# A change to a kernel

A Trainium2 kernel in Tile. Each change is traced through the code before it is run; then its result is given, and at the end why.

## The inputs

From the reference program:

~~~python
D_MODEL = 2048
BATCH = 1
SEQ = 256
DEPTH = 4
N_MIXERS = 4
N_SSD = (DEPTH + 3) // 4
N_FOX = (DEPTH + 2) // 4
N_MLA = (DEPTH + 1) // 4
N_S5 = DEPTH // 4
ALPHA = (2.0 * DEPTH) ** 0.25
BETA = (8.0 * DEPTH) ** -0.25
LN_EPS = 1e-5
RMS_EPS = 1e-6
Q_BLOCK = 128
SSD_EXPAND = 2
SSD_D_INNER = SSD_EXPAND * D_MODEL
SSD_HEADDIM = 64
SSD_HEADS = SSD_D_INNER // SSD_HEADDIM
SSD_GROUPS = 8
SSD_STATE = 128
SSD_CONV = 4
SSD_CHUNK = 128
SSD_CONV_DIM = SSD_D_INNER + 2 * SSD_GROUPS * SSD_STATE
SSD_IN_DIM = SSD_D_INNER + SSD_CONV_DIM + SSD_HEADS
DT_PROJ_SCALE = 0.1
FOX_HEADS = 16
FOX_HEAD_DIM = D_MODEL // FOX_HEADS
FOX_WIDTH = FOX_HEADS * FOX_HEAD_DIM
FOX_IN_DIM = 4 * FOX_WIDTH + FOX_HEADS
FGATE_PROJ_SCALE = 0.1
MLA_HEADS = 16
MLA_Q_RANK = 512
MLA_KV_RANK = 512
MLA_NOPE = 128
MLA_ROPE = 64
MLA_V = 128
MLA_WIDTH = MLA_HEADS * MLA_V
MLA_IN_DIM = MLA_Q_RANK + MLA_KV_RANK + MLA_ROPE + MLA_WIDTH
ROPE_BASE = 10000.0
S5_WIDTH = D_MODEL
S5_GROUP = 16
~~~

The reference program's inputs, by name, type and shape:

~~~text
x: float32 [1, 256, 2048]
positions: int32 [1, 256]
ln_g: float32 [4, 2048]
ln_b: float32 [4, 2048]
ssd_w_in: float32 [1, 2048, 10304]
ssd_conv_w: float32 [1, 4, 6144]
ssd_conv_b: float32 [1, 6144]
ssd_dt_bias: float32 [1, 64]
ssd_a_log: float32 [1, 64]
ssd_d: float32 [1, 64]
ssd_norm_w: float32 [1, 4096]
ssd_w_out: float32 [1, 4096, 2048]
fox_w_in: float32 [1, 2048, 8208]
fox_f_bias: float32 [1, 16]
fox_w_out: float32 [1, 2048, 2048]
mla_w_in: float32 [1, 2048, 3136]
mla_q_norm: float32 [1, 512]
mla_kv_norm: float32 [1, 512]
mla_w_q_up: float32 [1, 512, 3072]
mla_w_kv_up: float32 [1, 512, 4096]
mla_w_out: float32 [1, 2048, 2048]
s5_w_in: float32 [1, 2048, 4096]
s5_lambda_re: float32 [1, 128, 64]
s5_lambda_im: float32 [1, 128, 64]
s5_log_step: float32 [1, 128]
s5_b_re: float32 [1, 128, 64, 16]
s5_b_im: float32 [1, 128, 64, 16]
s5_c_re: float32 [1, 128, 16, 64]
s5_c_im: float32 [1, 128, 16, 64]
s5_d: float32 [1, 2048]
s5_w_glu: float32 [1, 2048, 2048]
s5_b_glu: float32 [1, 2048]
s5_w_out: float32 [1, 2048, 2048]
~~~

## The kernel

This version passes the check below. Parts that the changes do not touch are left out, as marked.

~~~python
import heapq
import math
from contextlib import ExitStack
import numpy as np
import concourse.bass as bass
import concourse.tile as tile
from concourse import mybir
from concourse.masks import make_identity
F32 = mybir.dt.float32
F32R = mybir.dt.float32r
I32 = mybir.dt.int32
AF = mybir.ActivationFunctionType
ALU = mybir.AluOpType
AX = mybir.AxisListType
PSUM = bass.MemoryType.PSUM
P = 128
T = 256
D = 2048
KB = D // P
ALPHA = 8.0 ** 0.25
LN_EPS = 1e-5
RMS_EPS = 1e-6
BIG = 3.0e38
RSQRT_SEED = float(0x5F3759DF)
class Core:
    def __init__(self, tc, ctx, A):
        self.tc, self.nc, self.A = tc, tc.nc, A
        nc = self.nc
        pool = lambda name, bufs=1, **kw: ctx.enter_context(tc.tile_pool(name=name, bufs=bufs, **kw))
# ... lines 30 to 33 left out
        self.ps = pool("ps", 4, space=PSUM)
        self.dp = pool("dram", 1, space=bass.MemoryType.DRAM)
        self.ident = self.cp.tile([P, P], F32, name="ident")
# ... lines 37 to 41 left out
    def defer(self, n, fn, prio=0):
        self.seq += 1
        heapq.heappush(self.queue, (self.now + n, prio, self.seq, fn))
    def tick(self):
        self.now += 1
        while self.queue and self.queue[0][0] <= self.now:
            self.behind(heapq.heappop(self.queue)[3])
    def behind(self, fn):
        if self.last is None:
            return fn()
        with self.tc.issue_after(self.last):
            return fn()
    def hook(self):
        if self.hooks:
            self.hooks.pop(0)()
    def load_small(self):
        self.s5_in = self.cp.tile([P, 3, 64], F32, name="s5_in")
        for i, n in enumerate(("s5_lre", "s5_lim", "s5_ls")):
            self.nc.sync.dma_start(self.s5_in[:, i], self.A[n])
    def load_res(self, src):
        self.hres = self.cp.tile([P, 2, D], F32, tag="hres", name="hres")
        self.nc.sync.dma_start(self.hres, src.rearrange("(t p) d -> p t d", p=P))
    def store_res(self):
        self.res_d = self.dp.tile([T, D], F32, name="res_d")
        self.nc.sync.dma_start(self.res_d.rearrange("(t p) d -> p t d", p=P), self.hres)
    def causal(self, pool):
        m = pool.tile([P, 2, P], F32, name="mask")
        self.nc.gpsimd.memset(m, 0.0)
        self.nc.gpsimd.affine_select(m, m, [[0, 2], [-1, P]], ALU.is_ge, BIG, base=0, channel_multiplier=1)
        return m
    def raw(self, shape, name):
        return self.wp.tile(shape, F32, tag="raw", bufs=7, name=name)
    def half(self, src, i, n=2048, spare=None):
# ... lines 75 to 78 left out
        r = self.raw([P, n // 2], "raw")
        cols = [slice(p * (n // 2 // parts), (p + 1) * (n // 2 // parts)) for p in range(parts)]
        for p, c in enumerate(cols):
            if p:
                self.loads.pop(0)()
            nc.sync.dma_start(r[:, c], src[:, i * (n // 2) + c.start:i * (n // 2) + c.stop])
        if spare:
            if len(spare) == 1:
                (pool, t, b), = spare
                both = pool.tile([P, 2, n // 2], F32R, tag=t, bufs=b, name=f"w_{t}")
                hi, lo = both[:, 0], both[:, 1]
            else:
                hi, lo = (pool.tile([P, n // 2], F32R, tag=t, bufs=b, name=f"w_{t}") for pool, t, b in spare)
        else:
            hi, lo = (self.wp.tile([P, n // 2], F32R, tag=t, bufs=4, name=t) for t in ("whi", "wlo"))
        for c in cols:
            nc.scalar.copy(hi[:, c], r[:, c])
            nc.vector.tensor_tensor(lo[:, c], r[:, c], hi[:, c], op=ALU.subtract)
        return hi, lo
    def mm3(self, ps, s, m, first, last):
        mm = self.nc.tensor.matmul
        mm(ps, s[0], m[0], start=first, stop=False)
        mm(ps, s[0], m[1], start=False, stop=False)
        self.last = mm(ps, s[1], m[0], start=False, stop=last).ins
    def acc(self, name="acc"):
        return self.ps.tile([P, 512], F32, tag="acc", bufs=4, name=name)
    def aux(self, name="aux"):
        return self.ps.tile([P, 512], F32, tag="aux", bufs=4, name=name)
    def proj_T_steps(self, src, hT, ps, m=P, order=range(KB)):
        mm = self.nc.tensor.matmul
        for i in range(2):
            w = self.half(src, i, KB * m)
            for j in range(8):
                kb = 8 * i + j
                hi, lo = (x[:, j * m:(j + 1) * m] for x in w)
                mm(ps, hi, hT[2][order[kb]], start=kb == 0, stop=False)
                self.last = mm(ps[:, 0], lo, hT[0][order[kb]], start=False, stop=kb == KB - 1).ins
                if j == 7:
                    self.tick()
                yield
    def proj_T3(self, src, hT, ps):
        for i in range(2):
            w = self.half(src, i)
            for j in range(8):
                kb = 8 * i + j
                self.mm3(ps, [x[:, j * P:(j + 1) * P] for x in w], [x[kb] for x in hT[0:2]], kb == 0, kb == KB - 1)
            self.tick()
    def proj_T(self, src, hT, out, m=P, order=range(KB)):
        ps = self.acc("pT")[0:m].rearrange("p (n t) -> p n t", n=2)
        for _ in self.proj_T_steps(src, hT, ps, m, order):
            pass
        self.nc.vector.tensor_reduce(out, ps.rearrange("p n t -> p t n"), AX.X, ALU.add)
    def proj_tok(self, srcs, aT, n=512, before=None, tail=None, spare=None):
        ps = [self.acc("pt0"), self.acc("pt1")]
        N = 2 * len(srcs)
        h = 0
        hooked = bool(self.hooks)
        while h < N:
            last = tail is not None and h == N - 8
            m = 8 if last else 1
            if hooked and h == 0:
                m = 4 + len(spare or ())
                self.hooks = self.hooks(m)
            if before is not None:
                before(h - N + 8)
            ws = [self.half(srcs[(h + i) // 2], (h + i) % 2, 4 * n, spare[i - 4] if m > 1 and i > 3 else None) for i in range(m)]
            runs = [(i, t) for t in range(2) for i in range(m)] if m > 1 else [(0, None)]
            for r, (i, t) in enumerate(runs):
                if hooked:
                    self.hook()
                if last and r in tail:
                    tail[r](ps)
                for j in range(2):
                    for tt in range(2) if t is None else (t,):
# ... lines 153 to 155 left out
                        self.mm3(ps[tt][:, :n], a, w, kb == 0, kb == 2 * N - 1)
                if m == 1 or r % 2:
                    self.tick()
            h += m
        assert not hooked or not self.hooks
        return ps
    def proj_Tk(self, srcs, aT):
        ps = [self.acc("pk0"), self.acc("pk1")]
        mm = self.nc.tensor.matmul
        n = len(srcs)
        for q, src in enumerate(srcs):
            for i in range(2):
                w = self.half(src, i)
                for j in range(2):
                    kb = 4 * q + 2 * i + j
                    a = [x[kb] for x in aT[0:2]]
                    for c in range(4):
                        o = ps[c // 2][:, (c % 2) * T:(c % 2 + 1) * T]
                        ws = [x[:, j * 512 + c * P:j * 512 + (c + 1) * P] for x in w]
                        end = kb == 4 * n - 1 and c % 2 == 1
                        mm(o, ws[0], a[0], start=kb == 0 and c % 2 == 0, stop=False)
                        mm(o, ws[0], a[1], start=False, stop=False)
                        self.last = mm(o, ws[1], a[0], start=False, stop=end).ins
                self.tick()
        return [ps[c // 2][:, (c % 2) * T:(c % 2 + 1) * T] for c in range(4)]
    def rsqrt(self, v, n, tag):
        nc = self.nc
        seed = self.tp.tile([P, n], I32, tag=tag + "s", name="seed")
        nc.vector.tensor_scalar(seed, v.bitcast(I32), -0.5, RSQRT_SEED, op0=ALU.mult, op1=ALU.add)
        cur = seed.bitcast(F32)
        for it in range(3):
            t = self.tp.tile([P, n], F32, tag=tag + "t", name="nt")
            y = self.tp.tile([P, n], F32, tag=tag + "y", name="ny", bufs=4)
# ... lines 189 to 193 left out
    def rsqrt_half(self, h, tag):
        nc = self.nc
        seed = self.tp.tile([P, 1], I32, tag=tag + "s", name="seed")
        nc.vector.tensor_scalar(seed, h.bitcast(I32), -0.5, RSQRT_SEED - 2.0 ** 22 - 2.0 ** 31, op0=ALU.mult, op1=ALU.add)
        cur = seed.bitcast(F32)
        for it in range(3):
            t = self.tp.tile([P, 1], F32, tag=tag + "t", name="nt")
            y = self.tp.tile([P, 1], F32, tag=tag + "y", name="ny", bufs=4)
            nc.vector.tensor_scalar(t, cur, cur, h, op0=ALU.mult, op1=ALU.mult)
            nc.vector.tensor_scalar(y, t, 1.5, cur, op0=ALU.subtract, op1=ALU.mult)
            cur = y
        return cur
    def softplus_neg_abs(self, x, n, rows, work):
        nc = self.nc
        a, e, z, s = (work[0:rows, i * n:(i + 1) * n] for i in range(4))
        z2 = a
        nc.scalar.activation(a, x, AF.Abs)
# ... lines 211 to 221 left out
    def new_hT(self):
        tiles = [self.hp.tile([P, 2, 4, T], F32R, tag=f"h{c}", name=f"h{c}") for c in range(4)]
        return tuple([tiles[k // 4][:, i, k % 4] for k in range(KB)] for i in (0, 1, slice(0, 2)))
    def new_yT(self, pool, n=KB):
        yh = [pool.tile([P, T], F32R, name=f"yh{k}") for k in range(n)]
        yl = [pool.tile([P, T], F32R, name=f"yl{k}") for k in range(n)]
        return yh, yl
    def first_hT(self):
        nc, A = self.nc, self.A
        hT = self.new_hT()
        def load(k, n=2):
            raw = self.raw([P, n, T], "xraw")
            nc.sync.dma_start(raw, A["xT"][:, k:k + n, :])
            for j in range(n):
                nc.scalar.copy(hT[0][k + j], raw[:, j])
                nc.vector.tensor_tensor(hT[1][k + j], raw[:, j], hT[0][k + j], op=ALU.subtract)
        self.loads = [lambda k=k: load(k, 1) for k in range(2)] + [lambda k=k: load(k) for k in range(2, KB, 2)]
        return hT
    def split(self, hi, lo, f):
        self.nc.scalar.copy(hi, f)
        self.nc.vector.tensor_tensor(lo, f, hi, op=ALU.subtract)
    def out_layer(self, li, parts, gb_tiles, spare, out=None):
        nc = self.nc
        V = nc.vector
        st = self.tp.tile([P, 2, 4, 6], F32, tag="bnst", name="bnst")
        gb, mean, nm, rs = [None] * 8, [None] * 2, [None] * 2, [None] * 2
        hT = tuple([None] * KB for _ in range(3))
        def resid(t, cb, ps):
            r = self.hres[:, t, cb * 512:(cb + 1) * 512]
            V.scalar_tensor_tensor(r, r, ALPHA, ps, op0=ALU.mult, op1=ALU.add)
            V.bn_stats(st[:, t, cb, :], r)
        def stats(t):
            mv = self.tp.tile([P, 2], F32, tag="mv", name="mv", bufs=2)
            V.bn_aggr(mv, st[:, t])
            mean[t] = self.tp.tile([P, 1], F32, tag="mean", name="mean")
            V.tensor_scalar(mean[t], mv[:, 0:1], -1.0, None, op0=ALU.mult)
            ve = self.tp.tile([P, 1], F32, tag="ve", name="ve")
            V.tensor_scalar(ve, mv[:, 1:2], LN_EPS, 0.5, op0=ALU.add, op1=ALU.mult)
            rs[t] = self.rsqrt_half(ve, "ln")
            nm[t] = self.tp.tile([P, 1], F32, tag="nm", name="nm")
            V.scalar_tensor_tensor(nm[t], mv[:, 0:1], -1.0, rs[t], op0=ALU.mult, op1=ALU.mult)
# ... lines 263 to 282 left out
        def turn(t, k0, nk):
            c = k0 // 4
            if t == 0 and k0 % 4 == 0:
                x = self.hp.tile([P, 2, 4, T], F32R, tag=f"h{c}", name=f"h{c}")
                for i, n in enumerate((0, 1, slice(0, 2))):
                    hT[i][4 * c:4 * c + 4] = [x[:, n, k] for k in range(4)]
                tiles.append(x)
            pt = self.aux("ptr")
            for j in range(nk):
                nc.tensor.transpose(pt[:, j * P:(j + 1) * P], self.hres[:, t, (k0 + j) * P:(k0 + j + 1) * P], self.ident)
            src = pt[:, 0:nk * P].rearrange("p (a b) -> p a b", a=nk)
            hi, lo = (tiles[c][:, i, k0 % 4:k0 % 4 + nk, t * P:(t + 1) * P] for i in range(2))
            nc.scalar.copy(hi, src)
            V.tensor_tensor(lo, src, hi, op=ALU.subtract)
        tiles = []
        def load_gb(k):
            if k < 0:
                return
            c, i = divmod(k, 2)
            if gb[k] is None:
                pool, tag, n, bufs = gb_tiles.pop(0)
                x = pool.tile([P, n, 512], F32, tag=tag, name=f"gb{k}", bufs=bufs)
                gb[k:k + n] = [x[:, e] for e in range(n)]
            nc.sync.dma_start(gb[k], self.A[("ln_g", "ln_b")[i]][li:li + 1, c * 512:(c + 1) * 512].to_broadcast([P, 512]))
        def first(ps):
            resid(0, 3, ps[0])
            stats(0)
            aside = (0, 0, 2, 2) if out is not None else (3,) * 4
            for c in range(4):
                norm(0, 4 * c, 4, aside[c])
        for cb in range(3):
            for t, ps in enumerate(parts(cb, before=load_gb if cb == 2 else None)):
                resid(t, cb, ps)
        tail = {8: first}
        if out is None:
            tail[13] = lambda ps: turn(0, 0, 4)
            tail[15] = lambda ps: turn(0, 4, 4)
        ps = parts(3, tail=tail, spare=spare)
# ... lines 321 to 330 left out
        def hooks(m):
            at = {2: ((0, 8, 4),), m // 2 + 1: ((0, 12, 4),), m: ((1, 0, 2), (1, 2, 2)), m + 1: ((1, 4, 4),), m + 3: ((1, 8, 4),), m + 5: ((1, 12, 4),)}
            return [lambda k=k: [turn(*a) for a in at.get(k, ())] for k in range(m + 6)]
        self.hooks = hooks
        return hT
    def attend(self, logits, V, h, finish, shift=None):
        nc = self.nc
        def soft():
            lg = logits()
            mx = self.lt.tile([P, 2], F32, tag="mx", name="mx")
            nc.vector.tensor_reduce(mx[:, 0:1], lg[:, 0:128], AX.X, ALU.max)
            nc.vector.tensor_reduce(mx[:, 1:2], lg[:, 128:384], AX.X, ALU.max)
            nb = self.lt.tile([P, 2], F32, tag="nb", name="nb")
# ... lines 344 to 348 left out
            sm = self.lt.tile([P, 2], F32, tag="sm", name="sm")
            pr = self.lt.tile([P, 384], F32, tag="pr", name="pr")
            nc.scalar.activation(pr[:, 0:128], lg[:, 0:128], AF.Exp, bias=nb[:, 0:1], accum_out=sm[:, 0:1])
            nc.scalar.activation(pr[:, 128:384], lg[:, 128:384], AF.Exp, bias=nb[:, 1:2], accum_out=sm[:, 1:2])
            rc = self.lt.tile([P, 2], F32, tag="rc", name="rc")
# ... lines 354 to 357 left out
        def turn(pr):
            pT = self.aux("pT")
            for d, s in ((0, 0), (1, 2), (2, 1)):
                nc.tensor.transpose(pT[:, d * P:(d + 1) * P], pr[:, s * P:(s + 1) * P], self.ident)
            pt = self.lt.tile([P, 384], F32, tag="pt", name="pt")
            nc.scalar.copy(pt, pT[:, 0:384])
            self.defer(1, lambda: values(pt), -2)
        def values(pt):
            o = self.aux("o")
            v = V()
            nc.tensor.matmul(o[:, 0:256], v[:, 0, h * P:(h + 1) * P], pt[:, 0:256], start=True, stop=False)
            nc.tensor.matmul(o[:, 128:256], v[:, 1, h * P:(h + 1) * P], pt[:, 256:384], start=False, stop=True)
            finish(o)
        return soft
def ssd(C, hT, out):
    nc, A = C.nc, C.A
    mm, tr = nc.tensor.matmul, nc.tensor.transpose
    G, E, NH = 8, 8, 64
    with C.tc.tile_pool(name="ssd", bufs=1) as sp, C.tc.tile_pool(name="ssd_c", bufs=1) as vp, C.tc.tile_pool(name="ssd_t", bufs=1) as tp:
        arena = C.cp.tile([P, 4096], F32, tag="hres", name="arena")
        small = {}
        for k, shape in (("cw", [P, 48, 4]), ("cb", [P, 48]), ("nw", [P, 32]), ("dtb", [NH, 1]), ("alog", [NH, 1])):
            small[k] = sp.tile(shape, F32, name=k)
        cw, cb, nw, dtb = (small[k] for k in ("cw", "cb", "nw", "dtb"))
        dsk = sp.tile([P, NH], F32, name="dsk")
        a = sp.tile([NH, 1], F32, name="a")
        upm = sp.tile([P, P], F32, name="upm")
        def setup():
            for k in small:
                nc.sync.dma_start(small[k], A["ssd_" + k])
            nc.sync.dma_start(dsk, A["ssd_d"].to_broadcast([P, NH]))
            nc.vector.tensor_scalar(cw, cw, 0.5, None, op0=ALU.mult)
            nc.vector.tensor_scalar(cb, cb, 0.5, None, op0=ALU.mult)
            nc.scalar.activation(a, small["alog"], AF.Exp)
            nc.vector.tensor_scalar(a, a, -1.0, None, op0=ALU.mult)
            nc.gpsimd.memset(upm, BIG)
            nc.gpsimd.affine_select(upm, upm, [[1, P]], ALU.is_ge, -BIG, base=0, channel_multiplier=-1)
        C.defer(4, setup)
        yT = C.new_yT(sp, 32)
        acsT = sp.tile([NH, T], F32, name="acsT")
        acs_d = C.dp.tile([NH, T], F32, name="acs_d")
        tok = sp.tile([P, 6, NH], F32, name="tok")
        dt_t, acs_t, dte, eacs = [tok[:, c] for c in range(2)], [tok[:, 2 + c] for c in range(2)], tok[:, 4], tok[:, 5]
        def bc(x, g):
            return x[:, g * E:(g + 1) * E, None].to_broadcast([P, E, 64])
        def heads(x):
            return x.rearrange("p (e f) -> p e f", e=E)
        def conv(src, ti, pool_tag, bufs):
            u = vp.tile([P, T], F32, tag="u", name="u", bufs=2)
            C.proj_T(src, hT, u)
            c = vp.tile([P, T], F32, tag="conv", name="conv", bufs=2)
            nc.scalar.activation(c, u, AF.Identity, bias=cb[:, ti:ti + 1], scale=cw[:, ti, 3:4])
            for k in range(1, 4):
                nc.vector.scalar_tensor_tensor(c[:, k:], u[:, 0:T - k], cw[:, ti, 3 - k:4 - k], c[:, k:], op0=ALU.mult, op1=ALU.add)
            r = vp.tile([P, T], F32, tag=pool_tag, name=pool_tag, bufs=bufs)
            nc.scalar.activation(r, c, AF.Tanh)
            nc.vector.scalar_tensor_tensor(r, r, 1.0, c, op0=ALU.add, op1=ALU.mult)
            return r
        def decays():
# ... lines 417 to 425 left out
            for c in range(2):
                cs = slice(c * P, (c + 1) * P)
                nc.vector.tensor_tensor_scan(acsT[:, cs], one, x[:, cs], 0.0, op0=ALU.mult, op1=ALU.add)
            nc.scalar.dma_start(acs_d, acsT)
            nc.scalar.activation(x[:, 0:P], acsT[:, 0:P], AF.Exp, bias=acsT[:, P - 1:P], scale=-1.0)
            C.defer(2, lambda: turn_decays(dtT, x))
        def turn_decays(dtT, x):
            tps = C.aux("tps")
            for i, src in enumerate((dtT[:, 0:P], dtT[:, P:], acsT[:, 0:P], acsT[:, P:], x[:, 0:P])):
                tr(tps[:, i * NH:(i + 1) * NH], src, C.ident[0:NH, 0:NH])
            nc.vector.tensor_copy(tok[:, 0:5], tps[:, 0:5 * NH].rearrange("p (a b) -> p a b", a=5))
            nc.scalar.activation(eacs, acs_t[1], AF.Exp)
            decay_load(0)
            C.defer(1, lambda: decay(0))
        seg = arena[:, 0:2048].rearrange("p (e c l) -> p e c l", e=E, c=2)
        def decay_load(g):
            src = acs_d[g * E:(g + 1) * E, :].rearrange("e l -> (e l)")[None, :]
            nc.gpsimd.dma_start(arena[:, 0:2048], src.to_broadcast([P, 2048]))
        def decay(g):
            for e in range(E):
                for c in range(2):
                    s = acs_t[c][:, g * E + e:g * E + e + 1]
                    nc.vector.scalar_tensor_tensor(seg[:, e, c], seg[:, e, c], s, upm, op0=ALU.subtract, op1=ALU.min)
                if e % 2:
                    x = arena[:, (e - 1) * T:(e + 1) * T]
                    nc.scalar.activation(x, x, AF.Exp)
        def group(g):
# ... lines 453 to 463 left out
            S = {}
            def scores():
                cbp = C.aux("cbp")
                for c in range(2):
                    cs = slice(c * P, (c + 1) * P)
                    mm(cbp[:, cs], bT[:, cs], cT[:, cs], start=True, stop=True)
                tr(cbp[:, 256:384], bT[:, 0:P], C.ident)
                S["btok"] = vp.tile([P, P], F32, tag="btok", name="btok")
                nc.scalar.copy(S["btok"], cbp[:, 256:384])
                for e in range(0, E, 4):
                    m4 = arena[:, e * T:(e + 4) * T].rearrange("p (e x) -> p e x", e=4)
                    nc.vector.tensor_tensor(m4, m4, cbp[:, None, 0:256].to_broadcast([P, 4, 256]), op=ALU.mult)
            C.defer(3 if g else 6, scores)
            xp = []
            def turn_x(k, xc):
                if k == 0:
                    xp.extend((C.aux("xp0"), C.aux("xp1")))
                for c in range(2):
                    tr(xp[c][:, k * P:(k + 1) * P], xc[:, c * P:(c + 1) * P], C.ident)
                if k == 3:
                    inputs()
            def inputs():
                xs = S["xs"] = [tp.tile([P, 512], F32, tag=f"xs{c}", name=f"xs{c}") for c in range(2)]
                xdt = S["xdt"] = [tp.tile([P, 512], F32, tag=f"xdt{c}", name=f"xdt{c}") for c in range(2)]
                xdd = S["xdd"] = tp.tile([P, 512], F32, tag="xdd", name="xdd")
                for c in range(2):
                    nc.scalar.copy(xs[c], xp[c])
                    nc.vector.tensor_tensor(heads(xdt[c]), heads(xp[c]), bc(dt_t[c], g), op=ALU.mult)
                nc.gpsimd.tensor_tensor(heads(xdd), heads(xdt[0]), bc(dte, g), op=ALU.mult)
                for c in range(2):
                    nc.gpsimd.tensor_tensor(heads(xs[c]), heads(xs[c]), bc(dsk, g), op=ALU.mult)
                C.defer(1, within)
            def gate(c):
                xs = S["xs"]
                nc.gpsimd.tensor_tensor(xs[c], xs[c], zs[:, c], op=ALU.mult)
                nc.scalar.activation(S["off"], xs[c], AF.Square, accum_out=S["sq"][:, c:c + 1])
            def within():
                xs, xdt = S["xs"], S["xdt"]
                yd = [C.aux("yd0"), C.aux("yd1")]
                for c in range(2):
                    for e in range(E):
                        mm(yd[c][:, e * 64:(e + 1) * 64], seg[:, e, c], xdt[c][:, e * 64:(e + 1) * 64], start=True, stop=True)
                sps = C.aux("sps")
                mm(sps, S["btok"], S["xdd"], start=True, stop=True)
                st = S["st"] = tp.tile([P, 512], F32, tag="st", name="st")
                nc.scalar.copy(st, sps)
                S["sq"] = tp.tile([P, 2], F32, tag="sq", name="sq")
                S["off"] = tp.tile([P, 512], F32, tag="xdd", name="off")
                for c in range(2):
                    nc.vector.tensor_tensor(xs[c], yd[c], xs[c], op=ALU.add)
                gate(0)
                C.defer(1, across)
            def across():
                xs, off, sq = S["xs"], S["off"], S["sq"]
                ops = C.aux("ops")
                mm(ops, cT[:, P:], S["st"], start=True, stop=True)
                nc.vector.tensor_tensor(heads(off), heads(ops), bc(eacs, g), op=ALU.mult)
                nc.gpsimd.tensor_tensor(xs[1], xs[1], off, op=ALU.add)
                gate(1)
                ms = tp.tile([P, 2], F32, tag="ms", name="ms")
                nc.vector.tensor_scalar(ms, sq, 1.0 / 512, 4 * RMS_EPS, op0=ALU.mult, op1=ALU.add)
                rs = C.rsqrt(ms, 2, "gr")
                for c in range(2):
                    nc.scalar.activation(xs[c], xs[c], AF.Copy, scale=rs[:, c:c + 1])
                C.defer(6, turn_y)
                if g == G - 1:
                    C.load_res(A["x"])
            def turn_y():
                xs = S["xs"]
                for half in range(2):
                    pt = C.aux("ypt")
                    for j in range(2):
                        for c in range(2):
                            k0 = (2 * half + j) * P
                            tr(pt[:, j * T + c * P:j * T + (c + 1) * P], xs[c][:, k0:k0 + P], C.ident)
                    for j in range(2):
                        kb = 4 * g + 2 * half + j
# ... lines 541 to 551 left out
def fox(C, hT, out):
    nc, A = C.nc, C.A
    H = 16
    pool = C.tc.tile_pool
    with pool(name="fox", bufs=1) as fp, pool(name="fox_t", bufs=2) as tp, \
            pool(name="s5q", bufs=1) as pq, pool(name="fox_w", bufs=1) as wp, pool(name="s5p", bufs=1) as pp:
        C.lt = tp
        mask = C.causal(fp)
        V = [fp.tile([P, 2, 512], F32, tag=f"V{g}", name=f"V{g}") for g in range(4)]
        def v_strip(cb):
            ps = C.proj_tok([A["fox_v"][cb, q] for q in range(4)], hT, spare=[((wp, "y3l", 1), (wp, "w", 1))])
            for t in range(2):
                nc.scalar.copy(V[cb][:, t], ps[t])
        v_strip(0)
        fb = fp.tile([H, 1], F32, name="fb")
        nc.sync.dma_start(fb, A["fox_fb"])
        x, lf, one = V[2][0:H, 0, 0:T], V[2][0:H, 0, T:], V[2][0:H, 1, 0:T]
# ... lines 569 to 573 left out
        cum = fp.tile([H, T], F32, name="cum")
        nc.vector.tensor_tensor_scan(cum, one, lf, 0.0, op0=ALU.mult, op1=ALU.add)
        cum_d = C.dp.tile([H, T], F32, name="cum_d")
        nc.sync.dma_start(cum_d, cum)
        cq = fp.tile([P, H, 2], F32, name="cq")
        def turn_cum():
            cps = C.acc("cps")
            for t in range(2):
                nc.tensor.transpose(cps[:, t * H:(t + 1) * H], cum[:, t * P:(t + 1) * P], C.ident[0:H, 0:H])
            nc.vector.tensor_copy(cq, cps[:, 0:2 * H].rearrange("p (t h) -> p h t", t=2))
# ... lines 584 to 594 left out
        def load_ck(h):
            if h < H:
                cks[h] = tp.tile([P, 2, P], F32, tag="ck", name="ck", bufs=3)
                nc.sync.dma_start(cks[h].rearrange("p a b -> p (a b)"), cum_d[h:h + 1, :].to_broadcast([P, T]))
        def head(h):
            ck = cks.pop(h)
            load_ck(h + 1)
            ckm = tp.tile([P, 2, P], F32, tag="ckm", name="ckm")
# ... lines 603 to 607 left out
            for nm in ("fox_q", "fox_k"):
                s = tp.tile([P, T], F32, tag=nm, name=nm)
# ... lines 610 to 612 left out
            def logits():
                lps = C.aux("lps")
                mm = nc.tensor.matmul
                mm(lps[:, 0:128], q[:, 0:128], k[:, 0:128], start=True, stop=True)
                mm(lps[:, 128:256], q[:, 128:256], k[:, 128:256], start=True, stop=True)
                mm(lps[:, 256:384], q[:, 128:256], k[:, 0:128], start=True, stop=True)
                lg = tp.tile([P, 384], F32, tag="lg", name="lg")
                nc.vector.scalar_tensor_tensor(lg[:, 0:256], lps[:, 0:256], sc, ckm.rearrange("p a b -> p (a b)"),
                                               op0=ALU.mult, op1=ALU.subtract)
                nc.vector.scalar_tensor_tensor(lg[:, 256:384], lps[:, 256:384], sc, ck[:, 0, :], op0=ALU.mult, op1=ALU.subtract)
                return lg
            def finish(o):
                if h % 4 == 0:
                    g = h // 4
                    for i, tag in enumerate((f"V{g - 1}" if g else "y0h", f"y{g}l")):
                        t = (wp if tag == "y3l" else fp).tile([P, 4, T], F32R, tag=tag, name=f"y{g}{i}")
                        yT[i][h:h + 4] = [t[:, n] for n in range(4)]
                y = tp.tile([P, T], F32, tag="yf", name="yf")
                nc.vector.scalar_tensor_tensor(y, o[:, 0:T], 0.5, th, op0=ALU.mult, op1=ALU.mult)
                C.split(yT[0][h], yT[1][h], y)
            C.defer(2, C.attend(logits, lambda: V[h // 4], h % 4, finish, shift=cq[:, h, :]))
            z = tp.tile([P, T], F32, tag="z", name="z", bufs=1)
            C.proj_T(A["fox_z"][h], hT, z)
            th = tp.tile([P, T], F32, tag="th", name="th")
# ... lines 637 to 646 left out
TWO_PI = 2.0 * math.pi
PI_A = 6.28125
PI_B = round((TWO_PI - PI_A) * 2.0 ** 21) / 2.0 ** 21
PI_C = float(np.float32(TWO_PI - PI_A - PI_B))
ROUND = 1.5 * 2.0 ** 23
PI_MAX = 3.1415925
def reduce_angle(nc, r, k, ang):
    nc.vector.tensor_scalar(k, ang, 1.0 / TWO_PI, ROUND, op0=ALU.mult, op1=ALU.add)
    nc.vector.tensor_scalar(k, k, ROUND, None, op0=ALU.subtract)
    nc.vector.scalar_tensor_tensor(r, k, -PI_A, ang, op0=ALU.mult, op1=ALU.add)
    nc.vector.scalar_tensor_tensor(r, k, -PI_B, r, op0=ALU.mult, op1=ALU.add)
    nc.vector.scalar_tensor_tensor(r, k, -PI_C, r, op0=ALU.mult, op1=ALU.add)
    nc.vector.tensor_scalar(r, r, PI_MAX, -PI_MAX, op0=ALU.min, op1=ALU.max)
def mla(C, hT, out):
    nc, A = C.nc, C.A
    H, R, NR = 16, 64, 512
    mm = nc.tensor.matmul
    with C.tc.tile_pool(name="mla", bufs=1) as mp, C.tc.tile_pool(name="mla_w", bufs=1) as wp, C.tc.tile_pool(name="mla_t", bufs=2) as tp:
        C.lt = tp
        mask = C.causal(mp)
        pos_i = mp.tile([P, 2], I32, name="pos_i")
        nc.sync.dma_start(pos_i, A["pos"])
        frq = mp.tile([P, 32], F32, name="frq")
        nc.sync.dma_start(frq, A["inv_freq"])
        qn = mp.tile([P, 2, 4], F32, name="qn")
        nc.sync.dma_start(qn, A["mla_nT"])
        pos = mp.tile([P, 2], F32, name="pos")
        nc.vector.tensor_copy(pos, pos_i)
        ang = mp.tile([P, 2, 32], F32, name="ang")
        for t in range(2):
            nc.vector.tensor_scalar(ang[:, t], frq, pos[:, t:t + 1], None, op0=ALU.mult)
        red = mp.tile([P, 2, 32], F32, name="red")
        kk = mp.tile([P, 2, 32], F32, name="kk")
        reduce_angle(nc, red, kk, ang)
        sin = mp.tile([P, 2, 32], F32, name="sin")
        cos = mp.tile([P, 2, 32], F32, name="cos")
        nc.scalar.activation(sin, red, AF.Sin)
        half_pi = mp.tile([P, 1], F32, name="half_pi")
# ... lines 685 to 687 left out
        def rope(dst, src, t, n):
            c = cos[:, t, None, :].to_broadcast([P, n, 32])
            s = sin[:, t, None, :].to_broadcast([P, n, 32])
            u = tp.tile([P, 8, 32], F32, tag="ru", name="ru")[:, 0:n]
            v = tp.tile([P, 8, 32], F32, tag="rv", name="rv")[:, 0:n]
# ... lines 693 to 695 left out
            u = tp.tile([P, 8, 32], F32, tag="ru", name="ru")[:, 0:n]
            v = tp.tile([P, 8, 32], F32, tag="rv", name="rv")[:, 0:n]
# ... lines 698 to 700 left out
        lat = mp.tile([P, 2, 2 * NR + R], F32, tag="lat", name="lat")
# ... lines 702 to 707 left out
        sq = mp.tile([P, 4], F32, name="sq")
        for t in range(2):
            for l in range(2):
                junk = tp.tile([P, NR], F32, tag="qr", name="junk")
                nc.scalar.activation(junk, lat[:, t, l * NR:(l + 1) * NR], AF.Square, accum_out=sq[:, 2 * t + l:2 * t + l + 1])
        ms = mp.tile([P, 4], F32, name="ms")
# ... lines 714 to 720 left out
        for l in range(2):
            hi, lo = ([t[:, k] for k in range(4)] for t in (mp.tile([P, 4, T], F32R, tag=f"l{n}{l}", name=f"l{n}{l}") for n in "hl"))
            for half in range(2):
                pt = C.aux("latp")
                for j in range(2):
                    for t in range(2):
                        k0 = l * NR + (2 * half + j) * P
                        nc.tensor.transpose(pt[:, j * T + t * P:j * T + (t + 1) * P], lat[:, t, k0:k0 + P], C.ident)
                for j in range(2):
                    kb = 2 * half + j
                    src, w = pt[:, j * T:(j + 1) * T], qn[:, l, kb:kb + 1]
                    nc.scalar.activation(hi[kb], src, AF.Copy, scale=w)
                    nc.vector.scalar_tensor_tensor(lo[kb], src, w, hi[kb], op0=ALU.mult, op1=ALU.subtract)
            latT.append((hi, lo))
        kr = mp.tile([P, 2, 2, R], F32, name="kr")
        kpe = mp.tile([P, T], F32, name="kpe")
        kps = C.aux("kps")
        for t in range(2):
            rope(kr[:, t, 0:1], lat[:, t, None, 2 * NR:], t, 1)
# ... lines 740 to 742 left out
        zs = [(wp if g == 3 else mp).tile([P, 4, T], F32, tag=f"zs{g}", name=f"zs{g}", bufs=1) for g in range(4)]
        zs = [zs[h // 4][:, h % 4] for h in range(H)]
        for h in range(H):
            C.proj_T(A["mla_z"][h], hT, zs[h])
            th = tp.tile([P, T], F32, tag="th", name="th")
            nc.scalar.activation(th, zs[h], AF.Tanh, scale=0.5)
            nc.vector.scalar_tensor_tensor(zs[h], th, 1.0, zs[h], op0=ALU.add, op1=ALU.mult)
        qpe = mp.tile([P, 8, T], F32, tag="lat", name="qpe")
        for s in range(2):
            ps = C.proj_tok([A["mla_qr"][s, 0]], latT[0])
            for t in range(2):
                qr = tp.tile([P, 8, R], F32, tag="qr", name="qr")
                rope(qr, ps[t].rearrange("p (a b) -> p a b", a=8), t, 8)
                pt = C.aux("qrp")
                for k in range(4):
                    nc.tensor.transpose(pt[:, k * P:(k + 1) * P], qr[:, 2 * k:2 * k + 2].rearrange("p a b -> p (a b)"), C.ident)
# ... lines 759 to 761 left out
        BLOCKS = ((0, 0, 0), (1, 1, 1), (2, 1, 0))
        def part(t):
            return slice(t * P, (t + 1) * P)
        def logits2(h, q, k, lg):
            lps = [C.aux("lps0"), C.aux("lps1")]
            for i in range(2):
                for d, qt, kt in BLOCKS:
                    mm(lps[i][:, part(d)], q[i][:, part(qt)], k[i][:, part(kt)], start=d == 0, stop=False)
            for d, qt, kt in BLOCKS:
                for i, m in ((0, 0), (1, 1), (0, 1), (1, 0)):
                    rows, out = slice(64 * i, 64 * i + 64), slice(64 * m, 64 * m + 64)
                    mm(lps[i][out, part(d)], qpe[rows, h // 2, qt * P + 64 * m:qt * P + 64 * m + 64], kpe[rows, part(kt)],
                       start=False, stop=d == 2)
            for i in range(2):
                t = lg[i] = tp.tile([P, 384], F32, tag="lg", name="lg")
# ... lines 777 to 779 left out
        def head(h, lg, V):
            def finish(o):
                y = tp.tile([P, T], F32, tag="yf", name="yf")
                nc.vector.scalar_tensor_tensor(y, o[:, 0:T], 0.5, zs[h], op0=ALU.mult, op1=ALU.mult)
                C.split(yT[0][h], yT[1][h], y)
            return C.attend(lambda: lg[h % 2], lambda: V[0], h % 4, finish)
        def pair(h, q, k, V):
            lg = {}
            logits2(h, q, k, lg)
            head(h, lg, V)()
            C.defer(1, head(h + 1, lg, V))
        for g in range(4):
            qs, ks, Vs = [], [], []
            for nm, l, dst in (("mla_qn", 0, qs), ("mla_kn", 1, ks)):
                for c, ps in enumerate(C.proj_Tk([A[nm][g, 0]], latT[l])):
                    s = tp.tile([P, T], F32, tag=nm, name=nm, bufs=5)
# ... lines 796 to 799 left out
            V = wp.tile([P, 2, 512], F32, tag="Vg", name="Vg", bufs=2)
# ... lines 801 to 808 left out
def s5_params(C, sp, sq):
    nc, A = C.nc, C.A
    V, G = nc.vector, nc.gpsimd
    M, Ad, Sb = ALU.mult, ALU.add, ALU.subtract
    NJ = 64
    C.W_d = C.dp.tile([4, 2, P, 2, 512], F32, name="W_d")
    C.P_d = C.dp.tile([4, P, 4, 2, 4, 64], F32, name="P_d")
    C.K_d = C.dp.tile([4, 2, 2, 16, 2, 4, 112], F32, name="K_d")
    C.A_d = C.dp.tile([P, 4, 2, 2, NJ], F32, name="A_d")
    work = [sp.tile([P, 8, NJ], F32, tag="st", name="work", bufs=2) for _ in range(2)]
    lre, lim, ls, k, r, pm, ki, ar, ai, e1, er, sn, cs, u = (work[i // 8][:, i % 8] for i in range(14))
    qr, qi = sp.tile([P, NJ], F32, name="qr"), sp.tile([P, NJ], F32, name="qi")
    lre, lim, ls = (C.s5_in[:, i] for i in range(3))
    s2k, ki = ki, ki.bitcast(I32)
    def expm1(x):
        V.tensor_scalar(x, x, -88.1, 88.8, op0=ALU.max, op1=ALU.min)
        V.tensor_scalar(k, x, 1.0 / math.log(2.0), ROUND, op0=M, op1=Ad)
        V.tensor_scalar(k, k, ROUND, None, op0=Sb)
        V.scalar_tensor_tensor(r, k, -LN2_HI, x, op0=M, op1=Ad)
        V.scalar_tensor_tensor(r, k, -LN2_LO, r, op0=M, op1=Ad)
        V.tensor_scalar(pm, r, 1.0 / 5040, None, op0=M)
        for f in (720, 120, 24, 6, 2, 1):
            V.scalar_tensor_tensor(pm, pm, 1.0 / f, r, op0=Ad, op1=M)
        V.tensor_scalar(ki, k, 127.0, 2.0 ** 23, op0=Ad, op1=M)
# ... lines 833 to 861 left out
    pw = sq.tile([P, 5, 2, NJ], F32, name="pw")
# ... lines 863 to 892 left out
    powers = [sp.tile([P, 2, 2, 2, NJ], F32, tag="pn", name="at", bufs=3) for _ in range(2)]
    for n in range(4):
        at = powers[n // 2][:, n % 2]
# ... lines 896 to 911 left out
    bd = [sq.tile([P, 4, 2, 32], F32, name=f"bd{n}") for n in range(2)]
    kt = [sq.tile([P, 112], F32, name=f"kt{n}") for n in range(2)]
    eye, skip = sq.tile([P, 16], F32, name="eye"), sq.tile([P, 16], F32, name="skip")
# ... lines 915 to 920 left out
    def turn(n, st, pn, d):
        wp = C.aux("wp").rearrange("p (q b c f) -> p q b c f", q=2, b=2, c=2)
        for qq in range(2):
            for c in range(2):
                nc.tensor.transpose(wp[:, qq, :, c, :], st[:, c, 2 * qq:2 * qq + 2].rearrange("p e s i -> p (e s i)"), C.ident)
        wt = sp.tile([P, 512], F32, tag="wt", name="wt", bufs=2)
        nc.scalar.copy(wt, wp.rearrange("p q b c f -> p (q b c f)"))
        kp = C.aux("kp")
        for c in range(2):
            for e in range(2):
# ... lines 931 to 939 left out
    def store_k(n):
        ft, gh = n // 4, n % 4
        for e in range(2):
            nc.scalar.dma_start(C.K_d[ft, gh // 2, e, :, gh % 2].rearrange("i b f -> b i f"), kt[n % 2][64 * e:64 * e + 64])
    bcs = {}
    def load_bc(n):
        if n < 16:
            bcs[n] = sq.tile([P, 4, 4, 16], F32, tag="bc", name="bc", bufs=4)
            G.dma_start(bcs[n], A["s5_bc"][n])
# ... lines 949 to 954 left out
    for n in range(16):
        if n > 1:
            store_k(n - 2)
        if turns:
            turns()
        js = slice(4 * n, 4 * n + 4)
        bc = bcs.pop(n)
        load_bc(n + 2)
        bre, bim, cre, cim = (bc[:, i] for i in range(4))
        q = lambda x: x[:, js, None].to_broadcast([P, 4, 16])
        bb = sq.tile([P, 2, 4, 16], F32, tag="bb", name="bb")
        t0 = sq.tile([P, 4, 5, 16], F32, tag="t0", name="t0")
        t1 = sq.tile([P, 4, 5, 16], F32, tag="t1", name="t1")
# ... lines 968 to 974 left out
        for b in range(2):
            rows = slice(64 * b, 64 * b + 64)
            G.tensor_copy(d[rows, :, :, 16 * b:16 * b + 16], bb[rows].rearrange("p c j i -> p j c i"))
        def outer(dst, re, im, nk, up):
            L = lambda c: pw[:, 0:nk, c, js].rearrange("p k j -> p j k")[:, :, :, None].to_broadcast([P, 4, nk, 16])
            X = lambda x: x[:, :, None, :].to_broadcast([P, 4, nk, 16])
# ... lines 981 to 991 left out
        st = sp.tile([P, 2, 4, 4, 16], F32, tag="st", name="wn", bufs=2)
        outer(st, bb[:, 0], bb[:, 1], 4, True)
        pn = sp.tile([P, 2, 4, 5, 16], F32, tag="pn", name="pn", bufs=3)
        outer(pn, cre, cim, 5, False)
        C.pool_last = G.dma_start(C.P_d[n // 4, :, n % 4], pn[:, :, :, 1:5].rearrange("p c j r i -> p c j (r i)")).ins
# ... lines 997 to 1002 left out
def s5(C, hT, out):
    nc, A = C.nc, C.A
    mm, tr = nc.tensor.matmul, nc.tensor.transpose
    L, NC = 4, 64
    if C.W_d is None:
        C.load_small()
        with C.tc.tile_pool(name="s5p", bufs=1) as pp:
            for _ in s5_params(C, pp, pp):
                pass
    with C.tc.tile_pool(name="s5", bufs=1) as sp, C.tc.tile_pool(name="s5_w", bufs=1) as wp, C.tc.tile_pool(name="s5_t", bufs=1) as tp:
        bg = sp.tile([P, KB], F32, name="bg")
        nc.sync.dma_start(bg, A["s5_bgT"])
        nc.vector.tensor_scalar(bg, bg, 0.5, None, op0=ALU.mult)
        a4 = sp.tile([P, 4, 2, 2, 4, 16], F32, tag="a4s", name="a4s")
        nc.sync.dma_start(a4.rearrange("p n k c f j -> p (n k c f j)"), C.A_d.rearrange("p n k c j -> p (n k c j)"))
        PIECE, FIRST, SIZE = (0, 1, 1, 2), (0, 1, 3), (1, 2, 1)
        X = [None] * 3
        uX, U, UN = {}, {}, {}
        def mats(src):
            t = wp.tile([P, 1024], F32, tag="mats", name="mats", bufs=3)
            nc.gpsimd.dma_start(t, src)
            return t
        def shifts(ft, h2):
            t = wp.tile([P, 848], F32, tag="mats", name="shifts", bufs=3)
            for e in range(2):
                src = C.K_d[ft, h2, e].rearrange("i g b f -> i (g b f)")
                src = bass.AP(src.tensor, src.offset, [[16, L], list(src.ap[0]), [1, 848]])
                nc.gpsimd.dma_start(t[64 * e:64 * e + 64], src)
            return t
        def scan(pc):
# ... lines 1033 to 1036 left out
            def mac(dst, src, n, w):
# ... lines 1038 to 1040 left out
                t = wp.tile([P, 2, 512], F32, tag="sc", name="sc", bufs=1)
                size = 2 * fj * (w or 1)
                t0, t1 = ((t[:, i, 0:size].rearrange("p (c j m) -> p c j m", c=2, m=w) if w else
                           t[:, i, 0:size].rearrange("p (c j) -> p c j", c=2)) for i in range(2))
# ... lines 1045 to 1067 left out
        def u_strip(ft):
            both = UN[ft] = sp.tile([P, 2, 1024], F32, tag=f"xu{ft}", name=f"xu{ft}")
            x = uX[ft] = both[:, 0].rearrange("p (s q c) -> p s q c", s=L, q=4)
            srcs = [A["s5_u"][ft, q] for q in range(4)]
            def put(gq, ps):
                nc.scalar.copy(x[:, :, gq].rearrange("p s (k m) -> p s k m", k=4), ps.rearrange("p (m k s) -> p s k m", k=4, s=L))
            if C.hooks:
                xt = wp.tile([P, 2, 512], F32, tag="sc", name="xt", bufs=1)
# ... lines 1076 to 1078 left out
                def turn0():
                    for a in range(2):
                        ua = C.aux("ua")
                        for i in range(2):
                            for t in range(2):
                                gq = 2 * a + i
                                tr(ua[:, i * T + t * P:i * T + (t + 1) * P], xt[:, t, gq * P:(gq + 1) * P], C.ident)
                        for i in range(2):
                            put(2 * a + i, ua[:, i * T:(i + 1) * T])
                    C.defer(1, lambda: turn1(ft, x))
# ... lines 1089 to 1095 left out
        def turn1(ft, x):
            w = [mats(C.W_d[ft, h2].rearrange("p g f -> p (g f)")).rearrange("p (g q b c f) -> p g q b c f", g=2, q=2, b=2, c=2)
                 for h2 in range(2)]
            ut = wp.tile([P, 2, 8, L, 16], F32, tag="ut", name="ut")
            for hq in range(2):
                tp1 = C.aux("tp1")
                for s in range(L):
                    tr(tp1[:, (L - 1 - s) * P:(L - s) * P], x[:, s, 2 * hq:2 * hq + 2].rearrange("p a c -> p (a c)"), C.ident)
                src = tp1.rearrange("p (s g i) -> p s g i", s=L, g=8)
                nc.scalar.copy(ut[:, hq].rearrange("p g s i -> p s g i"), src)
            C.defer(1, lambda: turn2(ft, ut, w))
        def turn2(ft, ut, w):
            un = U[ft] = UN[ft][:, 1].rearrange("p (g a c) -> p g a c", g=4, a=4)
            for hq in range(2):
                tp2 = C.aux("tp2")
                for g in range(4):
                    tr(tp2[:, g * P:(g + 1) * P], ut[:, hq, 2 * g:2 * g + 2].rearrange("p e s i -> p (e s i)"), C.ident)
                nc.scalar.copy(un[:, :, 2 * hq:2 * hq + 2].rearrange("p g a c -> p g (a c)"), tp2.rearrange("p (g c) -> p g c", g=4))
            for h2 in range(2):
                C.defer(1 + h2, lambda h2=h2: enter(ft, h2, un, w[h2]))
        def enter(ft, h2, un, w):
            pc = PIECE[ft]
            if X[pc] is None:
                pool, tag = ((sp, "XA"), (C.cp, "hres"), (sp, "XC"))[pc]
                X[pc] = pool.tile([P, 2, SIZE[pc], 16, NC], F32, tag=tag, name=f"X{pc}")
# ... lines 1121 to 1144 left out
        def advance(share=SCAN_US):
            budget[0] = min(budget[0] + share, 2 * share)
            while budget[0] > 0 and len(done) < len(scans):
                us = next(scans[len(done)], None)
                if us is not None:
                    budget[0] -= us
                    continue
                pc = len(done)
                done.append(pc)
            if len(done) < 3:
                C.defer(1, advance)
        zs = [sp.tile([P, 4, T], F32, tag=f"zs{k}", name=f"zs{k}") for k in range(4)]
        zs = [zs[k // 4][:, k % 4] for k in range(KB)]
        def z_tile(kb):
            zps = C.acc("zps")[:, 0:T]
            C.proj_T3(A["s5_z"][kb], hT, zps)
            th = tp.tile([P, T], F32, tag="th", name="th", bufs=3)
            nc.scalar.activation(th, zps, AF.Tanh, scale=0.5)
            nc.vector.scalar_tensor_tensor(zs[kb], th, 1.0, zps, op0=ALU.add, op1=ALU.mult)
# ... lines 1164 to 1166 left out
        def y_load(k):
            ft, h2 = divmod(k, 2)
            tm = shifts(ft, h2)
            src = C.P_d[ft].rearrange("p h c j f -> p h (c j f)")[:, 2 * h2:2 * h2 + 2]
            if ft < 3:
                pm = mats(src)
            else:
                if h2 == 0:
                    rest.append(sp.tile([P, 2, 1024], F32, tag="XA", name="mats3"))
                pm = rest[0][:, h2]
                nc.gpsimd.dma_start(pm, src)
            held.append((k, C.now, tm, pm.rearrange("p (g c q e f) -> p g c q e f", g=2, c=2, q=2, e=2)))
        def outputs():
            k, since, tm, pm = held[0]
            wait = 4 if k == 6 else 5 if k == 7 else 3
            if C.now >= since + wait and (k > 5 or PIECE[k // 2] in done):
                held.pop(0)
                if k < 5:
# ... lines 1185 to 1197 left out
        def finish():
            if len(done) < 3:
                return C.defer(1, finish)
            for h2 in range(2):
                y_far(3, h2, rest[1 + h2])
        def y_near(ft, h2, tm):
            if h2 == 0:
                ys[ft] = wp.tile([P, 4, 4, NC], F32, tag="ys", name="ys")
# ... lines 1206 to 1233 left out
        def back1(ft, ys):
            yt = wp.tile([P, 2, L, 8, 16], F32, tag="ut", name="yt")
            for hq in range(2):
                yp2 = C.aux("yp2")
                for g in range(4):
                    tr(yp2[:, g * P:(g + 1) * P], ys[:, g, 2 * hq:2 * hq + 2].rearrange("p a c -> p (a c)"), C.ident)
                src = yp2.rearrange("p (g r i) -> p g r i", g=8, r=L)
                nc.scalar.copy(yt[:, hq].rearrange("p r g i -> p g r i"), src)
            C.defer(1, lambda: back2(ft, yt))
        def back2(ft, yt):
            y4 = sp.tile([P, 2, 4, T], F32R, tag=f"xu{ft}", name=f"y4{ft}")
            for hq in range(2):
# ... lines 1246 to 1249 left out
                for a in range(2):
# ... lines 1251 to 1253 left out
                    g = tp.tile([P, T], F32, tag="gl", name="gl", bufs=2)
# ... lines 1255 to 1265 left out
        for kb in range(KB):
            s = tp.tile([P, T], F32, tag="th", name="sg", bufs=3)
            C.proj_T(A["s5_glu"][kb], (yh, yl, yb), s, order=order)
            nc.scalar.activation(s, s, AF.Tanh, bias=bg[:, kb:kb + 1], scale=0.5)
            y = tp.tile([P, T], F32, tag="th", name="yg", bufs=3)
# ... lines 1271 to 1278 left out
SCAN_US = 2.2
LAT_STRIPS = (364, 362, 362)
LAYERS = {0: ssd, 1: fox, 2: mla, 3: s5}
def body(tc, A, out, layers=(0, 1, 2, 3)):
    nc = tc.nc
    with ExitStack() as ctx:
        C = Core(tc, ctx, A)
        hT = C.first_hT()
        if layers[0] != 0:
            C.load_res(A["x"])
        C.W_d = None
        for n, li in enumerate(layers):
            hT = LAYERS[li](C, hT, out if n == len(layers) - 1 else None)
def t_blocks(w, m=P):
    K, Cn = w.shape
    return np.ascontiguousarray(w.reshape(K // P, P, Cn // m, m).transpose(2, 1, 0, 3).reshape(Cn // m, P, K // P * m))
def k_blocks(w, n=512):
    K, Cn = w.shape
    return np.ascontiguousarray(w.reshape(K // 512, 4, P, Cn // n, n).transpose(3, 0, 2, 1, 4).reshape(Cn // n, K // 512, P, 4 * n))
def prep(inp):
# ... lines 1299 to 1339 left out
    o["inv_freq"] = np.ascontiguousarray(np.tile(frq[None].astype(np.float32), (P, 1)))
# ... lines 1341 to 1347 left out
    def pairs(a):
        r = a.shape[2:]
        a = a.reshape((2, 2, 16, 2, 64) + r)
        return np.ascontiguousarray(np.moveaxis(a, (1, 4, 2, 0, 3), (0, 1, 2, 3, 4)).reshape((P, 64) + r))
# ... lines 1352 to 1356 left out
def kernel(**inputs):
    import concourse.bacc as bacc
    from concourse.bass_utils import run_bass_kernel_spmd
    nc = bacc.Bacc("TRN2", target_bir_lowering=False, num_devices=1)
    arrays = {f"in_{k}": v for k, v in prep(inputs).items()}
    A = {k[3:]: nc.dram_tensor(k, v.shape, mybir.dt.from_np(v.dtype), kind="ExternalInput").ap() for k, v in arrays.items()}
    out = nc.dram_tensor("out", (T, D), F32, kind="ExternalOutput").ap()
    with tile.TileContext(nc) as tc:
        body(tc, A, out)
    r = run_bass_kernel_spmd(nc, [arrays], core_ids=[0])
    return r.results[0]["out"].reshape(1, T, D)
~~~

## The check

Each version is built for the chip and then run in the instruction-level simulator with its race detector on. The run must end, and the outputs must be finite and agree with the reference within bounds. A version can fail by a data race, a semaphore race, a deadlock, NaN or inf, wrong values, a read of memory that it has not written, or a refusal by the build. The simulator fills memory that was never written with NaN and refuses most reads of bytes that still belong to an earlier tile. Tile gives a tile its slot at its first write; tiles of one tag take their slots in the order in which the code first writes them, while other ready work may be reordered; a deadlock over slots is found when the kernel is built.

## Change 1, to the kernel above

~~~diff
--- before.py
+++ after.py
@@ -500,9 +500,11 @@
             def within():
                 xs, xdt = S["xs"], S["xdt"]
                 yd = [C.aux("yd0"), C.aux("yd1")]
-                for c in range(2):
+                for first in range(2):
                     for e in range(E):
-                        mm(yd[c][:, e * 64:(e + 1) * 64], seg[:, e, c], xdt[c][:, e * 64:(e + 1) * 64], start=True, stop=True)
+                        for c, k, m in ((first, 0, 0), (first, 0, 1), (1 - first, 1, 1)):
+                            rows, out, f = (slice(64 * i, 64 * i + 64) for i in (k, m, e))
+                            mm(yd[c][out, f], seg[rows, e, c, out], xdt[c][rows, f], start=m == 0 or (first == 0 and e == 0), stop=m == 0 or (first == 1 and e == E - 1))
                 sps = C.aux("sps")
                 mm(sps, S["btok"], S["xdd"], start=True, stop=True)
                 st = S["st"] = tp.tile([P, 512], F32, tag="st", name="st")
~~~

### Trace

1. The diff has one hunk, in `within`. The loop of 16 full matmuls becomes `first` × `e` × three triples, 48 matmuls of K=64, M=64, N=64. It touches `yd[0]` and `yd[1]` (tag "aux", one PSUM bank each), `seg` (arena, fp32) and `xdt[c]`. New names are `rows`, `out`, `f`, `first`, `k`, `m`. The start and stop flags change.

2. Names. `out` is assigned inside `within`, so it is local there and the parameter of `ssd` stays intact. `c` is rebound by the later `for c in range(2)`.

3. Operands. `seg[rows, e, c, out]` is 64 partitions × 64 columns, and `xdt[c][rows, f]` starts on the same partition, 0 or 64. The output starts at partition 64·m. The Trainium skill, "TensorE: Matmul & The Clock Gate", requires row and column tile positions to match these start partitions at 0/32/64/96; 0 and 64 qualify. At e=7, `f` is 448:512, inside the bank.

4. Arithmetic. The old matmul covers blocks (k,m) = (0,0), (0,1), (1,0), (1,1), and (1,0) is dropped. Is it zero? `upm` keeps BIG where column − partition ≥ 0, else −BIG. `decay` takes `min` with `upm` and then Exp, so partition > column gives 0. `scores` multiplies by the finite `cbp`. Block (1,0) has partitions 64:128 and columns 0:64, entirely zero. Dropping it changes nothing.

5. Sequence by hand, with L = partitions 0:64 and U = 64:128 of the output.
- first=0, e=0: yd0 L cols 0:64 (k0, start, stop); yd0 U (k0, start); yd1 U (k1, start).
- first=0, e=1: yd0 L cols 64:128 (start, stop); yd0 U (no start); yd1 U (k1, no start).
- e=2..7 repeat this pattern up to cols 448:512.
- first=1, e=0: yd1 L (k0, start, stop); yd1 U (k0, no start); yd0 U (k1, no start).
- first=1, e=7: yd1 L; yd1 U (k0, stop); yd0 U (k1, stop).

Each bank gets all 8 L blocks once and all 8 U blocks twice, from k0 and k1, with `seg` and `xdt` of the matching c.

6. Written-bits. Does the repeated `start` on L erase the partial sums in U? The Trainium skill, "PSUM — Partial Sum Buffer", states that a start clears bits over the whole bank but only on the quadrants written. L is quadrants 0 and 1, U is 2 and 3, so the U bits survive. In U, the single start at first=0, e=0 clears the bank on both tiles. Blocks e=1..7 find clear bits and overwrite, and the first=1 pass finds them set and adds. L blocks are single matmuls whose data stays when bits clear. The sums are right, and all 128 × 512 elements are written before `nc.vector.tensor_tensor(xs[c], yd[c], xs[c], op=ALU.add)`.

7. Row tiles in one bank. The same PSUM page warns that two TensorE writes from different row tiles of one tiling mode into one bank × quadrant collide when simultaneous. Queue order alone does not separate such writes, and matmuls on different row groups overlap. The banks and row tiles run as follows.
- first=0: yd0 takes only k0 and yd1 only k1.
- first=1: yd1 takes only k0 and yd0 only k1.

Within a phase no bank sees two row tiles.

8. The phase boundary needs its own trace. The order is #23 yd0 U k0, #24 yd1 U k1, #25 yd1 L k0, #26 yd1 U k0, #27 yd0 U k1.
- #24 and #25 are adjacent, with different row tiles in the same bank. Their quadrants are disjoint (2,3 against 0,1) and their columns are 448:512 against 0:64.
- #24 and #26 share bank and quadrants 2,3 with different row tiles. Only #25 lies between them, on another PE tile (row 0, column 0). Tiles at (64,64), (0,0) and (0,64) are all distinct, so all three can be in the array together, starting nanoseconds apart. #23 used tile (0,64), which may delay the weight load of #26, but it began before #24 and ends before it.
- #23 and #27 are a similar pair in yd0, further apart.

No semaphore separates #24 from #26: both write the same tile from one engine, and all inputs are already waited for. Disjoint columns do not avoid a bank collision.

9. Does the passing code close this? `logits2` alternates `lps[i]` with `rows` tied to i, so among its 64-row matmuls each bank sees one row tile. The new code swaps the row tile of each bank midway, a different pattern, so `logits2` settles nothing.

10. Exit of the loop. `sps` is another "aux" tile, in another bank. Allocation stays at three aux tiles of 4, with yd1 first written slightly earlier, still after yd0. Space does not grow.

11. Weighing. Shapes, values and written-bits hold. The remaining fault is the unordered pair of row tiles writing quadrants 2,3 of the yd1 bank at the switch from first=0 to first=1, reached in every group starting with g=0. How the detector judges a pair separated by one matmul is uncertain, and so is any builder check on the `stop` of L while U is open; the Trainium skill does not say. The forecast is a PSUM bank conflict between #24 and #26, with a pass as the next most likely outcome.

Verdict before the run: it fails with a data race (chance of passing: 40 in 100).

### Result

The version failed with a data race.

~~~text
PsumBankConflict: PSUM bank conflict (core 0): PE WRITE(yd1_899) and the earlier PE WRITE(yd1_899) both use PSUM bank 6, partitions 64-95, and nothing orders them: the earlier instruction is PE instruction #409 and engine PE is only synchronized with PE instructions through #374. PSUM collision: two Tensor Engine matmuls from different row tiles (stationary operands at SBUF partitions 64 and 0, tiling mode 64x64) write the same PSUM bank quadrant (partitions 64-127 and 64-127) without ordering. The PE array runs different row tiles of one tiling mode concurrently; on trn2 this is NRT error 1004 (PSUM_COLLISION) at 4 or more fp32 columns per matmul and silently wrong sums at 1-2 columns.
Prior Instruction I-923 :  PE Matmult out=[dt.float32@yd1_899_set+33216:[[512, 64], [1, 64]]] in=[dt.float32@xdt1_871_set+33216:[[512, 64], [1, 64]], dt.float32@arena_90_set+264128:[[4096, 64], [1, 64]]] start_tensor_calc=False stop_tensor_calc=False tile_size=(64, 64) tile_position=(64, 64) 
Current Instruction I-925 :  PE Matmult out=[dt.float32@yd1_899_set+32768:[[512, 64], [1, 64]]] in=[dt.float32@xdt1_871_set:[[512, 64], [1, 64]], dt.float32@arena_90_set+192:[[4096, 64], [1, 64]]] start_tensor_calc=False stop_tensor_calc=False tile_size=(64, 64) tile_position=(0, 64) 
~~~

## Trying a fix

Step 8 found this fault. I-923 is its #24, the `yd1` write from row tile 64, and I-925 its #26, from row tile 0; both use bank 6, partitions 64-127. PE is synchronized only through #374, so prior instruction #409 is unordered. Each row tile needs its own bank.

~~~diff
--- before.py
+++ after.py
@@ -501,9 +501,10 @@
                 xs, xdt = S["xs"], S["xdt"]
                 yd = [C.aux("yd0"), C.aux("yd1")]
+                yu = [C.aux("yu0"), C.aux("yu1")]
                 for first in range(2):
                     for e in range(E):
                         for c, k, m in ((first, 0, 0), (first, 0, 1), (1 - first, 1, 1)):
                             rows, out, f = (slice(64 * i, 64 * i + 64) for i in (k, m, e))
-                            mm(yd[c][out, f], seg[rows, e, c, out], xdt[c][rows, f], start=m == 0 or (first == 0 and e == 0), stop=m == 0 or (first == 1 and e == E - 1))
+                            mm((yd, yu)[k][c][out, f], seg[rows, e, c, out], xdt[c][rows, f], start=True, stop=True)
                 sps = C.aux("sps")
                 mm(sps, S["btok"], S["xdd"], start=True, stop=True)
@@ -514,4 +515,5 @@
                 for c in range(2):
                     nc.vector.tensor_tensor(xs[c], yd[c], xs[c], op=ALU.add)
+                    nc.vector.tensor_tensor(xs[c][64:128], yu[c][64:128], xs[c][64:128], op=ALU.add)
                 gate(0)
                 C.defer(1, across)
~~~

Row tile 0 now writes only `yd`, row tile 64 only `yu`, and every block is written once, so no partial sum relies on the written-bits. The second add covers partitions 64-127, all of which `yu` fills. The risk is the tag "aux": four tiles fill its four slots, and `sps` must wait for one. The add that frees `yd0` does not depend on `sps`, so a deadlock is unlikely. The changed rounding order should stay within bounds. Chance of passing: 84 in 100.

The patched version passed the check.

The run confirms that the patched kernel builds and ends, with no race reported and values within bounds; it was not run on a chip. The patch cures the fault. It gives up accumulation across the two row tiles in PSUM, takes two more "aux" tiles and makes `sps` wait for a slot. "Each row tile needs its own bank" is too strict: separate quadrants, or an order between the writes, would also do. No other printed place needs mending.

## Why change 1 failed

The rule comes from the message and from the Trainium skill, "PSUM — Partial Sum Buffer": different row tiles of one tiling mode must not write one bank × quadrant at once, whatever their columns, and queue order does not keep them apart. These matmuls have 64 columns, so a chip is harmed too if they overlap (not run). Before the change each matmul in this loop used all 128 rows, so the loop had no second row tile.

The trace in hindsight. Steps 7 and 8 decided it and hold: each phase alone is clean, and the switch between them is not. The result settles one doubt of step 11: one matmul between the pair does not order it for the detector. The build also accepted the `stop` on L while U was open. The yd0 pair #23 and #27 was not reached; the patched version lacks it, since `yd` takes only row tile 0. Step 6's sums were not run to the output, and the patched version does not rely on them, since it adds the two parts on VectorE. In step 8, the delay of #26's weight load was a guess.

To carry over. When a full matmul is split into 64-row tiles, list for each PSUM bank × quadrant which row tiles write it over the whole loop, phase switches included. Two row tiles of one tiling mode in the same bank quadrant can collide despite queue order and disjoint columns.
